# A change to a kernel

A Trainium2 kernel in raw Bass. Each change is traced through the code before it is run; then its result is given, and at the end why.

## The inputs

From the reference program:

~~~python
D_MODEL = 1024
BATCH = 1
SEQ = 512
DEPTH = 1
PLE_DIM = 256
MLA_HEADS = 4
QK_NOPE_DIM = 128
QK_ROPE_DIM = 64
QK_HEAD_DIM = QK_NOPE_DIM + QK_ROPE_DIM
V_HEAD_DIM = 128
Q_LORA_RANK = 256
KV_LORA_RANK = 128
ROPE_THETA = 10000.0
MLA_WIDTH = MLA_HEADS * V_HEAD_DIM
Q_BLOCK = 128
MLSTM_HEADS = 4
MLSTM_HEAD_DIM = 128
MLSTM_WIDTH = MLSTM_HEADS * MLSTM_HEAD_DIM
CONV_WIDTH = 4
CHUNK = 64
D_MIX = MLA_WIDTH + MLSTM_WIDTH
IN_SIZES = (Q_LORA_RANK, KV_LORA_RANK, QK_ROPE_DIM, MLSTM_WIDTH, MLSTM_WIDTH, MLSTM_WIDTH, MLSTM_WIDTH, MLSTM_HEADS, MLSTM_HEADS)
D_IN = sum(IN_SIZES)
D_FF = ((8 * D_MODEL + 3 * 256 - 1) // (3 * 256)) * 256
EPS = 1e-6
DIFF_HEADS = 4
DIFF_HEAD_DIM = 64
DIFF_WIDTH = DIFF_HEADS * 2 * DIFF_HEAD_DIM
FOX_HEADS = 8
FOX_HEAD_DIM = 64
FOX_WIDTH = FOX_HEADS * FOX_HEAD_DIM
MIX_WIDTH = DIFF_WIDTH + FOX_WIDTH
IN_COLS = 3 * DIFF_WIDTH + 3 * FOX_WIDTH + FOX_HEADS
D_FF_2 = 4 * D_MODEL
N_BUCKETS = 32
MAX_DISTANCE = 128
NEG = -1e30
def setup_inputs(seed=0):
    out = dict(first_inputs(seed))
    for name, value in second_inputs(seed + 1).items():
        if name != "x":
            out[name + "_2"] = value
    return out
def setup_inputs(seed=0):
    import zlib
    import numpy as np
    out = dict(_drawn_inputs(seed))
    spreads = {}
    factors = {'q_norm': 4.841,
     'kv_norm': 2.756,
     'conv_b': 14.835,
     'gate_bias_i': 200.0,
     'b_f_2': 48.032,
     'lam_q1_2': 200.0,
     'lam_k1_2': 4.229,
     'lam_q2_2': 120.336,
     'lam_k2_2': 21.592,
     'subln_g_2': 2.743,
     'mlstm_norm': 5.226}
    for name, (base, spread) in spreads.items():
        noise = np.random.default_rng([zlib.crc32(name.encode()), seed]).standard_normal(out[name].shape)
        drawn = base * np.exp(spread * noise) if base else spread * noise
        out[name] = __import__('jax').numpy.asarray(drawn.astype(out[name].dtype))
    for name, factor in factors.items():
        out[name] = (out[name] * factor).astype(out[name].dtype)
    return out
~~~

## The kernel

This version passes the check below. Parts that the changes do not touch are left out, as marked.

~~~python
import math
from contextlib import ExitStack
import numpy as np
import concourse.bass as bass
from concourse import mybir
F32 = mybir.dt.float32
F32R = mybir.dt.float32r
I32 = mybir.dt.int32
ALU = mybir.AluOpType
ACT = mybir.ActivationFunctionType
AXIS_X = mybir.AxisListType.X
P = 128
S = 512
ST = S // P
# ... lines 15 to 30 left out
DF_H, DF_D, FX_H, FX_D = 4, 64, 8, 64
# ... lines 32 to 77 left out
NORM_NO, SQ0, ADD0, RSTD0 = {}, {}, {}, {}
# ... lines 79 to 103 left out
HEADS = {"ml": ML_H, "mla": MLA_H, "df": DF_H, "fx": FX_H}
PER_UNIT = {"ml": (2, 1), "mla": (1, 1), "df": (2, 2), "fx": (1, 1)}
# ... lines 106 to 109 left out
FILLS = {"ml": {step: (key, 0, KD) for step, key in ((0, "mo2"), (1, "mo3"), (17, "cq0"), (18, "cq1"), (19, "ckv"), (20, "kpe"))},
         "mla": {0: ("qn1", 0, 2), 2: ("qn2", 0, 2), 4: ("qn3", 0, 2)},
         "df": (halves("dk1", 0, 1) | halves("dq2", 2, 3) | halves("dk2", 4, 5) | halves("dq3", 6, 7) | halves("dk3", 8, 9)
                | halves("fq0", 10, 11) | halves("fk0", 12, 13) | halves("gates2", 14, 15) | halves("fq1", 16, 17) | halves("fk1", 18, 19)),
         "fx": (halves("fq2", 1, 2) | halves("fk2", 4, 5) | halves("fq3", 7, 8) | halves("fk3", 10, 11)
                | eighth(0, 13) | eighth(1, 16) | eighth(2, 18) | eighth(3, 21) | eighth(4, 24) | eighth(5, 27) | eighth(6, 30) | eighth(7, 33))}
def fill_begun(a, step):
    f = FILLS[a].get(step)
    return f[0] if f and f[1] == 0 else None
def fill_ended(a, step):
    f = FILLS[a].get(step)
# ... lines 121 to 123 left out
SCORE0, EXP0, UNIT0, HEAD0 = {}, {}, {}, {}
_s = _e = _u = _h = 0
for _name in ATTN:
    SCORE0[_name], EXP0[_name], UNIT0[_name], HEAD0[_name] = _s, _e, _u, _h
    _s += HEADS[_name] * ST * PER_UNIT[_name][0]
    _e += HEADS[_name] * ST * PER_UNIT[_name][1]
    _u += HEADS[_name] * ST
    _h += HEADS[_name]
# ... lines 132 to 137 stand in the diff
PAIR_START, PAIR_COLS = (0, 3 * P), 11 * P
MIX_HI, MIX_LO, SET = 0, 8, 16
QH, QL, KH, KL, VH, VL, ROWS, SEL, BIAS = (SET + n for n in (0, 4, 8, 12, 16, 20, 24, 26, 12))
A_QPE, A_KH, A_KL, A_KPE_H, A_KPE_L, A_VH, A_VL = (SET + n for n in (8, 12, 16, 20, 21, 22, 26))
ARENA = SET + 30
# ... lines 143 to 157 left out
    return (df_tiles(h) if key[0] == "d" else FX_TILES[h])["low"]
PROB, MO, TMP, SSUM, SQ, RSTD, NTILES = 0, 4, 8, 10, 11, 13, 14
RANK_SQ = (PROB + 3, SQ + 1, MO + 2)
POS, TURNS = MO, MO + 1
# ... lines 162 to 168 stand in the diff
    h = (step - lag) // ST
    return h if step >= lag and (step - lag) % ST == 0 and h < HEADS[a] - (a == "ml") else None
def first_turn(it):
    return isinstance(it, int) and it == 0
def plan_psum(sem):
    uses, freed = {}, {}
    def use(key, bank, full, free, turns=1, step=0):
        uses[key] = (bank, freed.get(bank), full)
        freed[bank] = (free[0], free[1] + (turns - 1) * step)
# ... lines 178 to 185 left out
    def fill(key):
# ... lines 187 to 194 left out
            use(key, STAT_BANK, filled, split(key))
        elif key[:2] == "mo":
            use(key, STAT_BANK, slab(key), (sem.gate_in, int(key[2]) + 1))
        else:
# ... lines 199 to 204 stand in the diff
                stat(f"{a}{h}", sem.head_normed, tail + h)
            if fill_begun(a, step) and (a, step) not in DRAIN:
                fill(fill_begun(a, step))
        for u in range(HEADS[a] * ST):
            for j in range(per):
                n = SCORE0[a] + per * u + j
                if a == "ml" and j == 1:
                    free = (sem.gated, u + 1)
                else:
                    free = (sem.exp_done, EXP0[a] + PER_UNIT[a][1] * u + j + 1)
                use(("score", a, u, j), SCORE_BANKS[a][(per * u + j) % len(SCORE_BANKS[a])], (sem.score_ready, n + 1), free)
            n = UNIT0[a] + u
# ... lines 217 to 223 stand in the diff
        use(f"mv{t}", t, slab("mv", 3), split(f"mv{t}"))
    stat("attn_pre", sem.rstd_copied, 1)
    use("gates1", 4, slab("gates1"), (sem.gate_rows, 2))
# ... lines 227 to 232 left out
    attention("ml", 1)
# ... lines 234 to 246 left out
    attention("mla")
# ... lines 248 to 278 left out
    use(("stat", "df"), STAT_BANK, (sem.stat_ready, n + 1), (sem.root_done, n + 1))
    for t in range(ST):
        use(f"fv{t}", t + 3, slab("fv", 3), split(f"fv{t}"))
    for h in range(DF_H):
        filled = (sem.spread_ready, n + 1) if h == DF_H - 1 else (sem.df_spread, h + 1)
        use(("spread", f"df{h}"), DF_SPREAD_BANKS[h], filled, (sem.head_normed, ML_H + h + 1))
# ... lines 285 to 308 left out
    use(("last", 0), 4, (sem.part_done, 3), (sem.half_added, KD))
    use(("last", 1), 5, (sem.slab_used, NSLABS), (sem.half_added, KD + 1))
# ... lines 311 to 313 left out
class Semaphores:
    def __init__(self, new):
# ... lines 316 to 325 left out
        self.sq_done = new("sq_done")
# ... lines 327 to 355 left out
        self.exp_done = new("exp_done")
        self.gated = new("gated")
        self.probs_ready = new("probs_ready")
# ... lines 359 to 362 left out
        self.ctx_scaled = new("ctx_scaled")
        self.head_normed = new("head_normed")
        self.mix_hi = new("mix_hi")
        self.mix_lo = new("mix_lo")
# ... lines 367 to 410 left out
        self.part_done = new("part_done")
        self.group_done = new("group_done")
        self.df_spread = new("df_spread")
        self.df_stat = new("df_stat")
# ... lines 415 to 420 stand in the diff
        def sb(name, shape, dt):
            return ctx.enter_context(nc.sbuf_tensor(name, shape, dt))
        h_sb = sb("residual", [P, KD, S], F32)
        u_at = nc.sbuf_base
        u_hi, u_lo = sb("u_hi", [P, KD, S], F32R), sb("u_lo", [P, KD, S], F32R)
        arena_at = nc.sbuf_base
        arena = sb("arena", [P, ARENA, S], F32R)
        part = nc.alloc_sbuf_tensor_at("part", [P, KD, S], F32, offset=u_at + -u_at % 32)
        kept = nc.alloc_sbuf_tensor_at("kept", [P, DF_H, S], F32, offset=arena_at + -arena_at % 32 + (MIX_HI + 4) * S * 4)
        tiles_at = nc.sbuf_base
        tiles = sb("tiles", [P, NTILES, S], F32)
# ... lines 432 to 439 left out
        rowsum = sb("rowsum", [P, NEXP], F32)
        rowinv = negmax
# ... lines 442 to 447 left out
        bank = [ctx.enter_context(nc.psum_tensor(f"bank{n}", [P, S], F32)) for n in range(8)]
        ident = square[:, 0]
# ... lines 450 to 456 left out
        sem = Semaphores(lambda name: ctx.enter_context(nc.semaphore(name)))
        uses = plan_psum(sem)
        slab_loaded = [ctx.enter_context(nc.semaphore(f"slab_loaded{n}")) for n in range(2)]
        key_twice = [ctx.enter_context(nc.semaphore(f"key_twice{h}")) for h in range(DF_H)]
        fox_query_set = [ctx.enter_context(nc.semaphore(f"fox_query_set{p}")) for p in range(FX_H // 2)]
        fox_key_set = [ctx.enter_context(nc.semaphore(f"fox_key_set{p}")) for p in range(FX_H // 2)]
        fox_rows_set = [ctx.enter_context(nc.semaphore(f"fox_rows_set{h}")) for h in range(FX_H)]
        x_loaded = [ctx.enter_context(nc.semaphore(f"x_loaded{k}")) for k in range(KD)]
        def full(eng, key, it=0, step=0):
            b, _, (filled, value) = uses[key]
            eng.wait_ge(filled, at(value, it, step))
            return bank[b]
# ... lines 469 to 502 left out
        def fx_rows(h):
            return slice((h % 2) * FX_D, (h % 2 + 1) * FX_D), 4 + h // 2
        block = ctx.enter_context(nc.Block())
        @block.sync
        def _(sp):
# ... lines 508 to 521 left out
            def twice(h):
                sp.wait_ge(sem.operand_lo, SPLIT_NO[f"dk{h}"] + 1)
                for j in range(2):
                    own, other = head_rows(j), head_rows(1 - j)
                    for tile in (df_tiles(h)["k"][j], df_tiles(h)["low"][j]):
                        sp.dma_start(arena[other, tile].bitcast(F32), arena[own, tile].bitcast(F32)).then_inc(key_twice[h], 16)
            def fox_query(p):
                sp.wait_ge(sem.operand_hi, SPLIT_NO[f"fq{p}"] + 1)
                for j in range(2):
                    own = head_rows(j)
                    sp.dma_start(arena[own, FX_TILES[p]["one"][j]].bitcast(F32), arena[own, FX_TILES[p]["q"][j]].bitcast(F32)).then_inc(fox_query_set[p], 16)
            def fox_key(p):
                sp.wait_ge(sem.operand_hi, SPLIT_NO[f"fk{p}"] + 1)
                for j in range(2):
                    own, other = head_rows(j), head_rows(1 - j)
                    sp.dma_start(arena[other, FX_TILES[p]["k"][j]].bitcast(F32), arena[own, FX_TILES[p]["k"][j]].bitcast(F32)).then_inc(fox_key_set[p], 16)
            def fox_rows():
                sp.wait_ge(sem.operand_lo, SPLIT_NO["ncum"] + 1)
                for h in range(FX_H):
                    other = head_rows(1 - h % 2)
                    sp.dma_start(arena[other, FX_TILES[h // 2]["low"][h % 2]].bitcast(F32), forget_rows[other, :].bitcast(F32)).then_inc(fox_rows_set[h], 16)
# ... lines 543 to 571 left out
        def _(pool):
# ... lines 573 to 576 left out
            def sum_of_squares(name):
                for k in range(1, KD):
                    pool.wait_ge(sem.sq_done, SQ0[name] + k + 1)
# ... lines 580 to 591 left out
            for k in range(1, KD):
                pool.wait_ge(sem.sq_done, SQ0["pre_2"] + k + 1)
# ... lines 594 to 615 left out
        def _(pe):
            def claim(key):
                b, before, _ = uses[key]
                if before:
                    pe.wait_ge(*before)
                return bank[b]
# ... lines 622 to 681 left out
            def stat(name):
                o = claim(("stat", name))
                if name == "cq":
                    pe.wait_ge(sem.sq_done, SQ0[name] + 2)
# ... lines 686 to 693 left out
                if "post" in name or not ADDS[name]:
                    pe.wait_ge(sem.sq_done, SQ0[name] + SQUARES[name])
# ... lines 696 to 701 left out
            def spread(name):
# ... lines 703 to 705 left out
                for i in token_tiles(name):
                    last = pe.matmul(o[:, i * P:(i + 1) * P], rstds[:, RSTD0[name], i:i + 1].to_broadcast([P, P]), ident, start=True, stop=True)
                last.then_inc(sem.spread_ready, 1)
            def projection(key, first=0, end=KD):
                if first == 0:
                    claim(key)
# ... lines 712 to 716 left out
            def fx_fill(key, first, end):
# ... lines 718 to 721 left out
                if m == 0:
                    pe.wait_ge(sem.mix_lo, HEAD0["df"] + DF_H)
                o, slot = claim(key), arrived("out2a", m // 2)
                for k in range(KD // 2):
                    last = three(o[:, :], slab(0, slot, m % 2 * (KD // 2) + k), pair(MIX_HI + k, MIX_LO + k), k == 0, k == KD // 2 - 1)
                last.then_inc(sem.slab_used if m % 2 else sem.part_ready, 1)
            def attention(a, score, values, tail, fill=projection):
                units = HEADS[a] * ST
                for step in range(units + LAG_TAIL[a]):
                    v = step - LAG_T
# ... lines 732 to 738 stand in the diff
                        last.then_inc(sem.pT_ready, 1)
                    if step < units:
                        score(step, step // ST, step % ST)
                    v = step - LAG_PV
                    if 0 <= v < units and v % 2:
                        h, i = v // ST, v % ST
                        b, before, _ = uses[("ctx", a, h)]
                        if i == 1 and before:
                            pe.wait_ge(*before)
                        pe.wait_ge(sem.pT_lo, UNIT0[a] + v + 1)
# ... lines 749 to 767 left out
                        last.then_inc(sem.ctx_ready, 1)
                    if tail and at_head(a, step, LAG_HEAD + 1) is not None:
                        stat(f"{a}{at_head(a, step, LAG_HEAD + 1)}")
                    if tail and at_head(a, step, LAG_HEAD + 3) is not None:
# ... lines 772 to 777 stand in the diff
            tokens("mv", "mv", fresh=0, norm="attn_pre")
            features("gates1", arrived("gates1"), 0, [u(k) for k in range(KD)]).then_inc(sem.slab_used, 1)
            pe.wait_ge(sem.square_loaded, 16)
            spread("attn_pre")
# ... lines 782 to 786 left out
            o = claim("gate_cols")
# ... lines 788 to 794 left out
            pe.matmul(claim("bias")[0:DF_H, :], rel_bias, onehot, start=True, stop=True).then_inc(sem.bias_ready, 1)
            def ml_score(n, h, i):
                w = (i + 1) * P
                o = claim(("score", "ml", n, 0))
# ... lines 799 to 822 left out
            for i in range(ST):
                x = [part[:, 2, i * P:(i + 1) * P] for part in (u_hi, u_lo)]
                three(claim(f"v{i}")[:, :], x, slab(0, slot, 4, S), True, True).then_inc(sem.values_ready, 1)
# ... lines 826 to 857 left out
            pe.wait_ge(sem.mix_lo, 8)
# ... lines 859 to 951 left out
            attention("df", df_score, lambda h, j: pair(VH + j, VL + j, cols_=slice(h * P, (h + 1) * P)), False)
            def df_stats():
                o = claim(("stat", "df"))
                for h in range(DF_H):
                    pe.wait_ge(sem.sq_done, SQ0["df"] + h + 1)
# ... lines 957 to 959 left out
            def df_spreads():
                pe.wait_ge(sem.rstd_done, NORM_NO["df"] + 1)
                for h in range(DF_H):
                    o = claim(("spread", f"df{h}"))
                    for i in range(ST):
                        factor = rstds[:, RSTD0["df"] + h, i:i + 1].to_broadcast([P, P])
                        last = pe.matmul(o[:, i * P:(i + 1) * P], factor, ident, start=True, stop=True)
                    last.then_inc(sem.spread_ready if h == DF_H - 1 else sem.df_spread, 1)
            for n in range(KD // 2):
                slot = arrived("fv", n)
                for k in (2 * n, 2 * n + 1):
                    for i in range(ST):
                        o = claim(f"fv{i}") if k == 0 else bank[uses[f"fv{i}"][0]]
                        x = [part_[:, k, i * P:(i + 1) * P] for part_ in (u_hi, u_lo)]
                        last = three(o[:, :], x, slab(0, slot, (k % 2) * ST, S), k == 0, k == KD - 1)
                last.then_inc(sem.slab_used, 1)
                if n == 0:
# ... lines 977 to 982 stand in the diff
                p, j = h // 2, h % 2
                if i == 0:
                    pe.wait_ge(sem.operand_lo, SPLIT_NO[f"fk{p}"] + 1)
# ... lines 986 to 989 left out
                for queries, keys in (("q", "k"), ("one", "low")):
                    pe.matmul(o[:, 0:w], arena[:, FX_TILES[p][queries][j], i * P:w], arena[:, FX_TILES[p][keys][j], 0:w],
                              start=queries == "q", stop=False)
                pe.matmul(o[:, i * P:w], ident_r, mask_r, start=False, stop=True).then_inc(sem.score_ready, 1)
            attention("fx", fx_score, lambda h, j: pair(VH + j, VL + j, cols_=slice(h // 2 * P, (h // 2 + 1) * P)), False, fx_fill)
            pe.wait_ge(sem.mix_lo, 20)
            def ob(m, c, part_, between=None):
                s = OUT2B[m // 2]
                pe.wait_ge(sem.slab_lo, s + 1)
                o = claim(("ob", m, c))
                for k in range(KD // 2):
                    last = three(o[:, part_], slab(0, out_slot(OUT2B, m // 2), m % 2 * (KD // 2) + k), pair(MIX_HI + 4 + k, MIX_LO + 4 + k, cols_=part_), k == 0, k == KD // 2 - 1)
# ... lines 1002 to 1020 left out
            for half in range(2):
# ... lines 1022 to 1042 left out
                def down(it, tiles_=range(2), half=half):
                    for i in tiles_:
                        o = None
                        for n in range(2):
                            slot = arrived(f"down_{half}", 2 * i + n, it, 4)
                            if n == 0:
                                key = ("down", half, i)
                                free = sem.half_copied if half == 0 else sem.half_added
                                o = claim(key) if first_turn(it) else bank[uses[key][0]]
                                if not first_turn(it):
                                    pe.wait_ge(free, at(i + 1 - 2, it, 2))
# ... lines 1054 to 1078 left out
        def _(act):
            def slab_hi(s, it=0, step=0):
# ... lines 1081 to 1086 left out
                nc.scalar.activation(w_hi[:, s % 2], raw[:, s % 2], ACT.Copy).then_inc(sem.slab_hi, 1)
            def out_hi(slabs, m):
# ... lines 1089 to 1091 left out
                nc.scalar.activation(w_hi[:, out_slot(slabs, m)], raw[:, s % 2], ACT.Copy).then_inc(sem.slab_hi, 1)
            def aside_hi(s):
                act.wait_ge(slab_loaded[s % 2], (s // 2 + 1) * 16)
                nc.scalar.activation(aside(s, 0), raw[:, s % 2], ACT.Copy).then_inc(sem.slab_hi, 1)
            def operand_hi(name, dst, src, scale=1.0):
                nc.scalar.activation(dst, src, ACT.Copy, scale=scale).then_inc(sem.operand_hi, 1)
# ... lines 1098 to 1107 left out
            def square_into(name, k, src):
# ... lines 1109 to 1117 left out
                nc.scalar.activation(dst, src, ACT.Square).then_inc(sem.sq_done, 1)
            def pre_hi(r, ready, s, norm=None, gain=None, also=None):
                hi = arena if r == 2 else u_hi
                for k in range(KD):
# ... lines 1122 to 1124 left out
                    nc.scalar.activation(hi[:, k], h_sb[:, k], ACT.Copy, scale=col(gain, k) if gain else 1.0).then_inc(sem.u_hi, 1)
# ... lines 1126 to 1131 left out
            def pre_hi_by_parts(r, name, norm, gain, between):
                for c, part_ in enumerate(PARTS):
                    for k in range(KD):
                        act.wait_ge(sem.h_done, H0[name] + c * KD + k + 1)
                        nc.scalar.activation(u_hi[:, k, part_], h_sb[:, k, part_], ACT.Copy, scale=col(gain, k)).then_inc(sem.u_hi, 1)
                        between(c, k)
                        if c:
                            nc.scalar.activation(t(k), h_sb[:, k], ACT.Square).then_inc(sem.sq_done, 1)
            def rows_of_factors(name):
                nc.scalar.activation(t(RSTD), full(act, ("spread", name))[:, :], ACT.Copy).then_inc(sem.rstd_copied, 1)
# ... lines 1142 to 1146 left out
            def attention(a, softmax, head, filled=None):
                units = HEADS[a] * ST
                per = PER_UNIT[a][1]
                slots = 4
                for step in range(units + LAG_TAIL[a]):
                    v = step - LAG_EXP
                    if 0 <= v < units:
                        if a != "ml" and v >= slots:
                            act.wait_ge(sem.pT_ready, UNIT0[a] + v - slots + 1)
                        for j in range(per):
                            softmax(v, v // ST, v % ST, j)
                    v = step - LAG_T
                    if 0 <= v < units:
                        n = UNIT0[a] + v
                        w = (v % ST + 1) * P
                        o = full(act, ("pT", a, v))
                        if n >= 4:
                            act.wait_ge(sem.ctx_ready, n // 2 - 1)
                        nc.scalar.activation(transposed(0, v % ST), by_key_tile(o, w), ACT.Copy).then_inc(sem.pT_hi, 1)
                    if fill_ended(a, step - 1):
                        filled(fill_ended(a, step - 1))
                    key = fill_begun(a, step)
                    if key and key[:2] == "oa":
                        if int(key[2]) % 2 == 0:
                            slab_hi(SLAB0["out2a"] + int(key[2]) // 2)
                    elif key and a != "mla":
                        slab_hi(SLAB0[key])
                    head(step)
            def softmax_exp(a):
                def run(n, h, i, j):
                    e = EXP0[a] + PER_UNIT[a][1] * n + j
                    w = (i + 1) * P
                    act.wait_ge(sem.negmax_done, e - ML_H * ST + 1)
                    o = bank[uses[("score", a, n, j)][0]]
                    nc.scalar.activation(tiles[:, PROB + exp_slot(a, n, j), 0:w], o[:, 0:w], ACT.Exp, bias=negmax[:, e:e + 1],
                                         accum_out=rowsum[:, e:e + 1]).then_inc(sem.exp_done, 1)
                return run
# ... lines 1184 to 1234 left out
                        act.wait_ge(sem.pT_ready, UNIT0["ml"] + ML_H * ST)
# ... lines 1236 to 1245 left out
                nc.scalar.activation(tiles[:, PROB + exp_slot("ml", n, 0), 0:w], o[:, 0:w], ACT.Exp,
                                     bias=neg_m[:, i * ML_H + h:i * ML_H + h + 1]).then_inc(sem.exp_done, 1)
# ... lines 1248 to 1257 left out
                        act.wait_ge(sem.head_normed, (0 if a == "ml" else ML_H) + h + 1)
# ... lines 1259 to 1263 left out
                    act.wait_ge(sem.mix_lo, HEAD0["ml"] + h - 1)
# ... lines 1265 to 1295 left out
            def plain_head(a, rows):
                def run(step):
                    if a == "mla" and step == 2:
                        act.wait_ge(sem.head_normed, ML_H)
                        nc.scalar.activation(ar(MIX_HI + 4 + ML_H - 1), t(TMP + 1), ACT.Copy).then_inc(sem.mix_hi, 1)
                    h = at_head(a, step, LAG_HEAD)
                    if h is not None:
                        r, tile = rows(h)
                        nc.scalar.activation(arena[r, MIX_HI + tile], full(act, ("ctx", a, h))[r, :], ACT.Copy).then_inc(sem.mix_hi, 1)
                return run
            attention("mla", softmax_exp("mla"), plain_head("mla", lambda h: (slice(0, P), h)), mla_filled)
            def copy_and_square(name, norm, slabs, it):
                for i in range(2):
# ... lines 1309 to 1314 left out
                    nc.scalar.activation(t(SQ + i), o[:, :], ACT.Square).then_inc(sem.sq_done, 1)
                    nc.scalar.activation(tiles[:, m], o[:, :], ACT.Copy).then_inc(sem.out_copied, 1)
            nc.scalar.activation(root_table[:, :], col("one"), ACT.Sqrt)
            def out1(m, c, part_):
# ... lines 1319 to 1321 left out
                nc.scalar.activation(tiles[:, SQ + m % 2, part_], o[:, part_], ACT.Square).then_inc(sem.sq_done, 1)
                nc.scalar.activation(tiles[:, m, part_], o[:, part_], ACT.Copy).then_inc(sem.out_copied, 1)
# ... lines 1324 to 1344 left out
            def glu(it):
                for i in range(4):
# ... lines 1347 to 1354 left out
                    else:
                        act.wait_ge(sem.hidden_scaled, at(m + 1, it, 2))
                        nc.scalar.activation(arena[:, at(m, it, 2)], t(SQ + m), ACT.Copy).then_inc(sem.hidden_hi, 1)
# ... lines 1358 to 1372 left out
            def keep_projection(k):
                if k == 1:
                    slab_hi(SLAB0["proj"] + 1)
                for n in range(k + 1 if k else 0, min(k + 2, KD)):
                    act.wait_ge(sem.y_scaled, Y0["ffn_post"] + n + 1)
                    nc.scalar.activation(t(n), full(act, f"proj{n}")[:, :], ACT.Copy).then_inc(sem.proj_done, 1)
            pre_hi(2, lambda k: act.wait_ge(sem.h_done, H0["ffn_post"] + k + 1), SLAB0["ple"], also=keep_projection)
            def next_hi(k):
                act.wait_ge(sem.h_done, H0["ple"] + k + 1)
                nc.scalar.activation(u_hi[:, k], h_sb[:, k], ACT.Copy, scale=col("ln_attn_pre_2", k)).then_inc(sem.u_hi, 1)
                nc.scalar.activation(t(k), h_sb[:, k], ACT.Square).then_inc(sem.sq_done, 1)
# ... lines 1384 to 1421 left out
            e_row, l_row = tiles[0:FX_H, PROB + 1], tiles[0:FX_H, PROB + 2]
            nc.scalar.activation(e_row, e_row, ACT.Exp, scale=-1.0).then_inc(sem.act_step, 1)
            act.wait_ge(sem.act_step, 2)
            nc.scalar.activation(l_row, e_row, ACT.Ln, bias=cols[0:FX_H, COLS["one"]:COLS["one"] + 1]).then_inc(sem.forget_log, 1)
            for h in range(DF_H):
                act.wait_ge(sem.ctx_scaled, h + 1)
                if h >= 2:
                    act.wait_ge(sem.df_stat, h - 1)
                nc.scalar.activation(t(SQ + h % 2), kept[:, h], ACT.Square).then_inc(sem.sq_done, 1)
            slab_hi(SLAB0["fv"] + 1)
            n = NORM_NO["df"]
            o = full(act, ("stat", "df"))
            all_roots = roots[:, RSTD0["df"]:RSTD0["df"] + DF_H].rearrange("p h n -> p (h n)")
            nc.scalar.activation(all_roots, o[:, 0:DF_H * ST], ACT.Sqrt, scale=1.0 / P, bias=col("eps_down")).then_inc(sem.root_done, 1)
            act.wait_ge(sem.forget_cum, 1)
            nc.scalar.activation(forget_rows[0:FX_H, :], tiles[0:FX_H, PROB + 3], ACT.Copy)
            operand_hi("ncum", forget_rows[HALF:HALF + FX_H, :], tiles[0:FX_H, PROB + 3])
            slab_hi(SLAB0["fv"] + 2)
            for h in range(DF_H):
                act.wait_ge(sem.head_normed, ML_H + h + 1)
                nc.scalar.activation(ar(MIX_HI + h), t(TMP + h % 2), ACT.Copy).then_inc(sem.mix_hi, 1)
            slab_hi(SLAB0["fv"] + 3)
            tokens_hi("fv", VH, "pre_2")
            def fx_filled(key):
                if key[:2] != "oa":
                    projected_hi(key)
# ... lines 1448 to 1454 stand in the diff
                if m >= 2:
                    act.wait_ge(sem.ssum_done, ADD0["post_2"] + m)
                nc.scalar.activation(tiles[:, SQ + m % 2, part_], tiles[:, m, part_], ACT.Square).then_inc(sem.sq_done, 1)
            def late_ob(m):
                act.wait_ge(sem.out_summed, m + 1 + KD // 2)
                act.wait_ge(sem.ssum_done, ADD0["post_2_b"] + max(m - 5, 0))
                nc.scalar.activation(tiles[:, SQ + m % 2, LATE], tiles[:, m, LATE], ACT.Square).then_inc(sem.sq_done, 1)
# ... lines 1462 to 1492 left out
            for half in range(2):
                first = KF1 + half * HALF2
                def up(it, half=half, first=first):
                    for i in range(2):
# ... lines 1497 to 1501 left out
                        nc.scalar.activation(arena[:, at(i, it, 2)], t(SQ + i), ACT.Copy).then_inc(sem.hidden_hi, 1)
# ... lines 1503 to 1507 left out
                def down(it, tiles_=range(2), half=half):
                    for i in tiles_:
# ... lines 1510 to 1512 left out
                        if half == 0:
                            o = full(act, ("down", 0, i), it, 4)
                            nc.scalar.activation(tiles[:, m], o[:, :], ACT.Copy).then_inc(sem.half_copied, 1)
                        else:
# ... lines 1517 to 1519 left out
                            nc.scalar.activation(t(SQ + i), tiles[:, m], ACT.Square).then_inc(sem.sq_done, 1)
# ... lines 1521 to 1526 left out
            for c, (name, part_) in enumerate((("mlp_post_2", EARLY), ("mlp_post_2_b", LATE))):
                act.wait_ge(sem.half_added, KD + c)
                act.wait_ge(sem.ssum_done, ADD0["mlp_post_2"] + KD - 1)
                nc.scalar.activation(tiles[:, SQ + 1, part_], tiles[:, KD - 1, part_], ACT.Square).then_inc(sem.sq_done, 1)
                root(name, D)
        @block.vector
        def _(dve):
# ... lines 1534 to 1538 left out
            def tt(o, a, b, op):
                return nc.vector.tensor_tensor(o, a, b, op)
# ... lines 1541 to 1573 left out
            def add_square(name, k, it=0, step=0, before=0):
                dve.wait_ge(sem.sq_done, at(SQ0[name] + k + 1, it, step))
                if before or not isinstance(it, int):
                    dve.wait_ge(sem.ssum_done, at(ADD0[name] + before, it, step))
                tt(t(SSUM), t(SSUM), t(SQ + k % 2), ALU.add).then_inc(sem.ssum_done, 1)
            def add_part(name, n, m, part_):
                dve.wait_ge(sem.sq_done, SQ0[name] + n + 1)
                dve.wait_ge(sem.ssum_done, ADD0[name] + n + (not name.endswith("_b")))
                tt(tiles[:, SSUM, part_], tiles[:, SSUM, part_], tiles[:, SQ + m % 2, part_], ALU.add).then_inc(sem.ssum_done, 1)
            def add_all(name):
                for k in range(1, KD):
                    dve.wait_ge(sem.sq_done, SQ0[name] + k + 1)
                    if k > 1:
                        dve.wait_ge(sem.ssum_done, ADD0[name] + k - 1)
                    tt(t(PROB), t(PROB), t(k), ALU.add).then_inc(sem.ssum_done, 1)
# ... lines 1589 to 1591 left out
            def inverse_root(name):
                n = RSTD0[name]
                dve.wait_ge(sem.root_done, NORM_NO[name] + 1)
                if name != "df":
                    i = token_tiles(name)
                    own = slice(i[0], i[-1] + 1)
                    nc.vector.reciprocal(rstds[:, n, own], roots[:, n, own]).then_inc(sem.rstd_done, 1)
# ... lines 1599 to 1604 left out
            def pre_lo(k, r, s, norm=None, gain=None):
# ... lines 1606 to 1608 left out
                else:
                    low(arena[:, KD + k], h_sb[:, k], arena[:, k]).then_inc(sem.u_lo, 1)
# ... lines 1611 to 1616 left out
            def post_norm(name, gain, then):
                factor = rstd(name)
# ... lines 1619 to 1639 left out
            def post_norm_by_parts(name, gain, r, pre_gain, between):
                for c, part_ in enumerate(PARTS):
                    own = name + "_b" * c
                    factor = rstd(own)
# ... lines 1644 to 1670 left out
            def attention(a, normalise, maxima, head, taken, split=None):
                units = HEADS[a] * ST
                for step in range(units + LAG_TAIL[a]):
                    v = step - LAG_LO
                    if 0 <= v < units:
                        n = UNIT0[a] + v
                        w = (v % ST + 1) * P
                        dve.wait_ge(sem.pT_hi, n + 1)
                        low(transposed(1, v % ST), by_key_tile(bank[uses[("pT", a, v)][0]], w),
                            transposed(0, v % ST)).then_inc(sem.pT_lo, 1)
                    normalise(step, units)
                    key = fill_ended(a, step - 1)
                    if key and taken:
                        taken(key)
                    if maxima and step < units:
                        maxima(step)
                    if key and split:
                        split(key)
                    key = fill_begun(a, step)
                    if key and key[:2] == "oa":
                        if int(key[2]) % 2 == 0:
                            slab_lo(SLAB0["out2a"] + int(key[2]) // 2)
                    elif key and a != "mla":
                        slab_lo(SLAB0[key])
                    head(step)
            def row_maxima(a):
                per = PER_UNIT[a][1]
                def run(step):
                    w = (step % ST + 1) * P
                    for j in range(per):
                        e = EXP0[a] + per * step + j
                        o = full(dve, ("score", a, step, j))
                        nc.vector.tensor_reduce(negmax[:, e:e + 1], o[:, 0:w], AXIS_X, ALU.max,
                                                negate=True).then_inc(sem.negmax_done, 1)
                return run
            def softmax(a, normalise):
                per = PER_UNIT[a][1]
                def run(step, units):
                    v = step - LAG_NORM
                    if 0 <= v < units:
                        e = EXP0[a] + per * v
                        dve.wait_ge(sem.exp_done, e + per)
                        link(nc.vector.reciprocal(rowinv[:, e:e + per], rowsum[:, e:e + per]))
                        normalise(v, e, (v % ST + 1) * P).then_inc(sem.probs_ready, 1)
                return run
            def one_softmax(a):
                def run(v, e, w):
                    p = tiles[:, PROB + exp_slot(a, v, 0), 0:w]
                    return nc.vector.tensor_scalar(p, p, rowinv[:, e:e + 1], None, ALU.mult)
                return run
# ... lines 1721 to 1782 left out
                    dve.wait_ge(sem.pT_ready, UNIT0["ml"] + ML_H * ST - (key == "cq0"))
# ... lines 1784 to 1811 left out
                    dve.wait_ge(sem.pT_ready, UNIT0["ml"] + v - 1)
                p = tiles[:, PROB + prob_slot("ml", v), 0:w]
                stt(p, o[:, 0:w], 1.0, tiles[:, PROB + exp_slot("ml", v, 0), 0:w], ALU.mult, ALU.mult,
                    accum_out=rowsum[:, e:e + 1]).then_inc(sem.gated, 1)
# ... lines 1816 to 1821 left out
            def mix_low(a, h, r, tile, src):
                dve.wait_ge(sem.mix_hi, HEAD0[a] + h + 1)
                low(arena[r, MIX_LO + tile], src, arena[r, MIX_HI + tile]).then_inc(sem.mix_lo, 1)
            def ml_normed(h):
                factor = rstd(f"ml{h}")
# ... lines 1827 to 1869 left out
            factor = rstd("cq")
            for n in range(2):
                stt(t(PROB + n), t(PROB + n), col("q_norm", n), factor[:, :], ALU.mult, ALU.mult).then_inc(sem.rank_scaled, 1)
            factor = rstd("ckv")
# ... lines 1874 to 1906 left out
            def plain_head(a, rows_of):
                def run(step):
                    if a == "mla" and step == 1:
                        ml_normed(ML_H - 1)
                    if a == "mla" and step == 2:
                        mix_low("ml", ML_H - 1, slice(0, P), 4 + ML_H - 1, t(TMP + 1))
                    h = at_head(a, step, LAG_HEAD)
                    if h is not None:
                        r, tile = rows_of(h)
                        mix_low(a, h, r, tile, bank[uses[("ctx", a, h)][0]][r, :])
                return run
# ... lines 1918 to 1945 left out
            def hidden(m, tile, lo, first, it):
                dve.wait_ge(sem.hidden_hi, at(first + tile + 1, it, 2))
                low(arena[:, at(lo + tile, it, 2)], t(SQ + m), arena[:, at(tile, it, 2)]).then_inc(sem.hidden_lo, 1)
            def glu(it):
                for i in range(4):
# ... lines 1951 to 1959 left out
                    if i % 2 == 0:
                        if not first_turn(it):
                            dve.wait_ge(sem.hidden_lo, at(m - 1, it, 2))
                        tt(t(TMP + m), o[:, :], t(RSTD), ALU.mult).then_inc(sem.gate_scaled, 1)
                    else:
                        tt(t(SQ + m), o[:, :], t(RSTD), ALU.mult).then_inc(sem.up_scaled, 1)
                        dve.wait_ge(sem.up_scaled, at(m + 1, it, 2))
                        dve.wait_ge(sem.silu_done, at(m + 1, it, 2))
                        tt(t(SQ + m), t(SQ + m), t(TMP + m), ALU.mult).then_inc(sem.hidden_scaled, 1)
# ... lines 1969 to 1992 left out
            def ple(m):
# ... lines 1994 to 1997 left out
                tt(gate, gate, t(m), ALU.mult).then_inc(sem.ple_scaled, 1)
                dve.wait_ge(sem.ple_scaled, m + 1)
                tt(h_sb[:, m], h_sb[:, m], gate, ALU.add).then_inc(sem.h_done, 1)
# ... lines 2001 to 2010 left out
            def projected(key):
# ... lines 2012 to 2015 left out
                tt(t(TMP), o[:, :], t(RSTD), ALU.mult).then_inc(sem.projected, 1)
# ... lines 2017 to 2035 left out
                p0, p1 = (tiles[:, PROB + exp_slot("df", v, j), 0:w] for j in range(2))
# ... lines 2037 to 2039 left out
            def df_head(step):
                h = at_head("df", step, LAG_HEAD)
                if h is not None:
                    o = full(dve, ("ctx", "df", h))
                    link(nc.vector.tensor_scalar(kept[:, h], o[:, :], DOWN, CLAMP, ALU.mult, ALU.min))
                    nc.vector.tensor_scalar(kept[:, h], kept[:, h], -CLAMP, None, ALU.max).then_inc(sem.ctx_scaled, 1)
            rows = slice(0, FX_H)
            raw_f = tiles[rows, TMP + 1]
            def df_taken(key):
# ... lines 2049 to 2051 left out
                tt(raw_f, full(dve, key)[rows, :], tiles[rows, RSTD], ALU.mult).then_inc(sem.forget_in, 1)
# ... lines 2053 to 2056 left out
            dve.wait_ge(sem.ctx_ready, UNIT0["fx"] // 2)
# ... lines 2058 to 2061 left out
            nc.vector.tensor_copy(forget_rows[:, :], col("zero").to_broadcast([P, S]))
# ... lines 2063 to 2069 left out
            inverse_root("df")
            dve.wait_ge(sem.operand_hi, SPLIT_NO["ncum"] + 1)
            low(forget_rows[GATE_F_ROW:GATE_F_ROW + FX_H, :], f, forget_rows[rows, :])
            low(forget_rows[HALF + GATE_F_ROW:HALF + GATE_F_ROW + FX_H, :], f, forget_rows[rows, :]).then_inc(sem.operand_lo, 1)
            slab_lo(SLAB0["fv"] + 2)
            def df_normed(h):
                factor = full(dve, ("spread", f"df{h}"))
                stt(t(TMP + h % 2), kept[:, h], sub_gain[:, 0:1], factor[:, :], ALU.mult, ALU.mult).then_inc(sem.head_normed, 1)
            df_normed(0)
            df_normed(1)
            for h in range(DF_H):
                mix_low("df", h, slice(0, P), h, t(TMP + h % 2))
                if h + 2 < DF_H:
                    dve.wait_ge(sem.mix_lo, HEAD0["df"] + h + 1)
# ... lines 2084 to 2096 stand in the diff
                if m == 0:
                    dve.wait_ge(sem.part_kept, KD)
                tt(tiles[:, m, part_], o[:, part_], part[:, m, part_], ALU.add).then_inc(sem.out_summed, 1)
            every = slice(0, S)
# ... lines 2101 to 2142 left out
            for half in range(2):
                first = KF1 + half * HALF2
                def up(it, half=half, first=first):
                    for i in range(2):
# ... lines 2147 to 2162 left out
                        tt(t(SQ + i), t(TMP + i), t(TMP + i), ALU.mult).then_inc(sem.hidden_scaled, 1)
# ... lines 2164 to 2169 left out
                def down(it, tiles_=range(2), half=half):
                    for i in tiles_:
                        for n in range(2):
                            slab_lo(SLAB0[f"down_{half}"] + 2 * i + n, it, 4)
                        if half == 1:
                            o = full(dve, ("down", 1, i), it, 4)
                            m = at(i, it, 2)
                            tt(tiles[:, m], tiles[:, m], o[:, :], ALU.add).then_inc(sem.half_added, 1)
# ... lines 2178 to 2184 left out
            def last_sum(c, part_):
                o = full(dve, ("last", c))
                tt(tiles[:, KD - 1, part_], tiles[:, KD - 1, part_], o[:, part_], ALU.add).then_inc(sem.half_added, 1)
# ... lines 2188 to 2190 left out
            for c, (name, part_) in enumerate((("mlp_post_2", EARLY), ("mlp_post_2_b", LATE))):
                factor = rstd(name)
                for k in range(KD):
                    if c == 0 and k == 3:
                        last_sum(1, LATE)
                    stt(tiles[:, k, part_], tiles[:, k, part_], col("ln_mlp_post_2", k), factor[:, part_], ALU.mult, ALU.mult).then_inc(sem.y_scaled, 1)
                    if k not in BY_POOL:
                        dve.wait_ge(sem.y_scaled, Y0[name] + k + 1)
                        tt(h_sb[:, k, part_], h_sb[:, k, part_], tiles[:, k, part_], ALU.add).then_inc(sem.h_done, 1)
# ... lines 2200 to 2319 left out
~~~

## The check

Each version is built for the chip and then run in the instruction-level simulator with its race detector on. The run must end, and the outputs must be finite and agree with the reference within bounds. A version can fail by a data race, a semaphore race, a deadlock, NaN or inf, wrong values, a read of memory that it has not written, or a refusal by the build. The simulator fills memory that was never written with NaN and refuses most reads of bytes that still belong to an earlier tile.

## Change 1, to the kernel above

~~~diff
--- before.py
+++ after.py
@@ -132,6 +132,7 @@
 NEXP = _e
 LAG_EXP, LAG_NORM, LAG_T, LAG_LO, LAG_PV = 1, 2, 3, 4, 5
 LAG_HEAD = LAG_PV + ST
+LAG_FACTOR = LAG_HEAD - 3
 LAG_TAIL = {"ml": LAG_PV + 1, "mla": LAG_PV + 1, "df": LAG_PV + 1, "fx": LAG_PV + 1}
 DF_SPREAD_BANKS = (0, 1, 2, 7)
 CONVERT_BEFORE = {1: 7, 2: 8, 4: 9, 6: 10, 8: 11, 10: 12}
@@ -162,7 +163,7 @@
 SIN, COS = POS, TURNS
 PT_BANKS, STAT_BANK = (3, 4), 7
 SCORE_BANKS = {"ml": (0, 1, 2, 6), "mla": (0, 1, 2), "df": (0, 1, 2, 6), "fx": (0, 1, 2)}
-CTX_BANKS = {"ml": (5,), "mla": (5, 6), "df": (5,), "fx": (5, 6)}
+CTX_BANKS = {"ml": (5,), "mla": (5, 6), "df": (5,), "fx": (5,)}
 def at(n, it, per):
     return it * per + n
 def at_head(a, step, lag):
@@ -199,6 +200,9 @@
             use(key, STAT_BANK, slab(key), (sem.projected, PROJECTED.index(key) + 1))
     def attention(a, tail=None):
         per, _ = PER_UNIT[a]
+        if a == "fx":
+            for h in range(FX_H):
+                use(("factor", h), 6, (sem.fox_factor, h + 1), (sem.fox_kept, h + 1))
         for step in range(HEADS[a] * ST + LAG_TAIL[a]):
             if tail and at_head(a, step, LAG_HEAD + 1) is not None:
                 h = at_head(a, step, LAG_HEAD + 1)
@@ -217,7 +221,7 @@
             use(("pT", a, u), PT_BANKS[n % 2], (sem.pT_ready, n + 1), (sem.pT_lo, n + 1))
             if u % ST == ST - 1:
                 n = HEAD0[a] + u // ST
-                free = {"ml": (sem.sq_done, SQ0.get(f"ml{u // ST}", 0) + 1), "df": (sem.ctx_scaled, u // ST + 1)}
+                free = {"ml": (sem.sq_done, SQ0.get(f"ml{u // ST}", 0) + 1), "df": (sem.ctx_scaled, u // ST + 1), "fx": (sem.fox_scaled, u // ST + 1)}
                 use(("ctx", a, u // ST), CTX_BANKS[a][u // ST % len(CTX_BANKS[a])], (sem.ctx_ready, (UNIT0[a] + u + 1) // 2), free.get(a, (sem.mix_lo, n + 1)))
     use("lambda", 4, (sem.lambda_ready, 1), (sem.lambda_exp, 1))
     for t in range(ST):
@@ -415,6 +419,10 @@
         self.sel_set = new("sel_set")
         self.bias_near = new("bias_near")
         self.fox_query = new("fox_query")
+        self.fox_inverse = new("fox_inverse")
+        self.fox_factor = new("fox_factor")
+        self.fox_kept = new("fox_kept")
+        self.fox_scaled = new("fox_scaled")
 def build(nc, xT, pT_in, pos_in, cols_in, square_in, onehot_in, relb_in, stream, out):
     scratch = nc.dram_tensor("bias_rows", [DF_H, S], F32, kind="Internal").ap()
     with ExitStack() as ctx:
@@ -732,7 +740,10 @@
                     if 0 <= v < units:
                         i = v % ST
                         o = claim(("pT", a, v))
-                        pe.wait_ge(sem.probs_ready, UNIT0[a] + v + 1)
+                        if a == "fx":
+                            pe.wait_ge(sem.exp_done, EXP0["fx"] + v + 1)
+                        else:
+                            pe.wait_ge(sem.probs_ready, UNIT0[a] + v + 1)
                         src = PROB + prob_slot(a, v)
                         for j in range(i + 1):
                             last = pe.transpose(o[:, j * P:(j + 1) * P], tiles[:, src, j * P:(j + 1) * P], ident)
@@ -772,6 +783,8 @@
                         spread(f"{a}{at_head(a, step, LAG_HEAD + 3)}")
                     if step in FILLS[a]:
                         fill(*FILLS[a][step])
+                    if a == "fx" and at_head("fx", step, LAG_FACTOR) is not None:
+                        fox_factor(at_head("fx", step, LAG_FACTOR))
             pe.wait_ge(sem.lambda_product, 1)
             pe.matmul(claim("lambda")[:, 0:2], col("one")[0:DF_D].to_broadcast([DF_D, P]), lam_prod[0:DF_D, :], start=True,
                       stop=True).then_inc(sem.lambda_ready, 1)
@@ -977,6 +990,12 @@
                     df_stats()
                 elif n == 1:
                     df_spreads()
+            def fox_factor(h):
+                o, e = claim(("factor", h)), EXP0["fx"] + h * ST
+                pe.wait_ge(sem.fox_inverse, h + 1)
+                for i in range(ST):
+                    last = pe.matmul(o[:, i * P:(i + 1) * P], rowinv[:, e + i:e + i + 1].to_broadcast([P, P]), ident, start=True, stop=True)
+                last.then_inc(sem.fox_factor, 1)
             def fx_score(n, h, i):
                 w = (i + 1) * P
                 o = claim(("score", "fx", n, 0))
@@ -1448,7 +1467,19 @@
                     return
                 m = int(key[2])
                 nc.scalar.activation(part[:, m], full(act, key)[:, :], ACT.Copy).then_inc(sem.part_kept, 1)
-            attention("fx", softmax_exp("fx"), plain_head("fx", fx_rows), fx_filled)
+            def fox_head(step):
+                h = at_head("fx", step, LAG_FACTOR + 1)
+                if h is not None:
+                    r, tile = fx_rows(h)
+                    if h:
+                        act.wait_ge(sem.mix_lo, HEAD0["fx"] + h)
+                    nc.scalar.activation(tiles[r, TMP + 1], full(act, ("factor", h))[r, :], ACT.Copy).then_inc(sem.fox_kept, 1)
+                h = at_head("fx", step, LAG_HEAD)
+                if h is not None:
+                    r, tile = fx_rows(h)
+                    act.wait_ge(sem.fox_scaled, h + 1)
+                    nc.scalar.activation(arena[r, MIX_HI + tile], tiles[r, TMP + 1], ACT.Copy).then_inc(sem.mix_hi, 1)
+            attention("fx", softmax_exp("fx"), fox_head, fx_filled)
             nc.scalar.activation(root_table[:, :], col("one"), ACT.Sqrt)
             def ob(m, c, part_):
                 act.wait_ge(sem.out_summed, m + 1 + c * KD // 2)
@@ -2084,13 +2115,30 @@
                     df_normed(h + 2)
             slab_lo(SLAB0["fv"] + 3)
             tokens_lo("fv", VH, VL, "pre_2")
+            def fox_inverse(step, units):
+                v = step - LAG_NORM
+                if 0 <= v < units and v % ST == ST - 1:
+                    e = EXP0["fx"] + v + 1 - ST
+                    dve.wait_ge(sem.exp_done, e + ST)
+                    nc.vector.reciprocal(rowinv[:, e:e + ST], rowsum[:, e:e + ST]).then_inc(sem.fox_inverse, 1)
+            def fox_head(step):
+                h = at_head("fx", step, LAG_HEAD)
+                if h is not None:
+                    r, _ = fx_rows(h)
+                    o = full(dve, ("ctx", "fx", h))
+                    dve.wait_ge(sem.fox_kept, h + 1)
+                    tt(tiles[r, TMP + 1], o[r, :], tiles[r, TMP + 1], ALU.mult).then_inc(sem.fox_scaled, 1)
+                h = at_head("fx", step, LAG_HEAD + 1)
+                if h is not None:
+                    r, tile = fx_rows(h)
+                    mix_low("fx", h, r, tile, tiles[r, TMP + 1])
             def fx_taken(key):
                 if key[:2] != "oa":
                     projected(key)
             def fx_split(key):
                 if key[:2] != "oa":
                     projected_lo(key)
-            attention("fx", softmax("fx", one_softmax("fx")), row_maxima("fx"), plain_head("fx", fx_rows), fx_taken, fx_split)
+            attention("fx", fox_inverse, row_maxima("fx"), fox_head, fx_taken, fx_split)
             clear_sum("post_2")
             def ob(m, c, part_):
                 o = full(dve, ("ob", m, c))
~~~

### Trace

1. The diff, hunk by hunk.
- `LAG_FACTOR = LAG_HEAD - 3` = 9 - 3 = 6. `LAG_TAIL` is unchanged context, so `"fx"` stays `LAG_PV + 1` = 6.
- `CTX_BANKS["fx"]` goes from (5, 6) to (5,).
- The plan gives ("factor", h) bank 6, filled by `fox_factor`, freed by `fox_kept`.
- The fx ctx use is freed by `fox_scaled` instead of `mix_lo`.
- Four new semaphores appear.
- The PE transpose for fx waits on `exp_done` instead of `probs_ready`.
- PE calls `fox_factor` at the end of a step, and the function is defined (a matmul of broadcast `rowinv` against `ident`).
- ACT `fox_head` copies the factor into `tiles[r, TMP + 1]`, and later copies that tile into `MIX_HI`.
- DVE gets `fox_inverse`, and a `fox_head` with the multiply and a delayed `mix_low`. The per-unit softmax normalisation leaves.

2. Step numbers for head h of fx. Units = 8 * 4 = 32. `fox_inverse` fires for v = 4h+3 at step 4h+5. PE `fox_factor` fires at 4h+6. The ACT factor copy is at lag 7, step 4h+7. The multiply and the ACT `mix_hi` copy are at lag 9, step 4h+9. `mix_low` is at lag 10, step 4h+10.

3. Does `rowinv = negmax` destroy a bias still to be read? For h=0 the DVE waits `exp_done >= EXP0+4`, so exps 0 to 3, the readers of those four bias columns, are complete. For h=7 it waits for EXP0+32. The columns rewritten are only e..e+3, and row maxima of later units write other columns. The `rowsum` columns are ordered by that same wait.

4. Is the probability tile ready and kept for the transpose? PE waits `exp_done >= EXP0+v+1`, the exp of unit v. The old code normalised in place at `exp_slot` and transposed from `prob_slot`, so both name one tile. ACT reuses a slot only after `pT_ready >= UNIT0+v-4+1`, meaning unit v-4 has been transposed. The DVE writer between them is gone. Unit 0, unit 16 and unit 31 follow the same formula.

5. Factor arithmetic. The matmul gives o[m, q] = sum over k of rowinv[k] * ident[k, q] = rowinv[q], one query per column, on every row. Four blocks of 128 columns fill one bank, each its own start/stop group. The context has queries on columns, so multiplying it by this factor equals normalising the probabilities by row. The operands are SBUF in and PSUM out, which PE may use.

6. Bank 6 within fx. Scores use 0, 1, 2; pT uses 3, 4; ctx uses 5; fills go to `STAT_BANK` 7 by the printed branches. Factor 0 waits for the previous owner through `claim`, and factor h+1 waits `fox_kept >= h+1`, which ACT raised at step 4h+7, ahead of PE step 4h+10. The lone overlap candidate was the old second ctx bank, and it has been taken out.

7. Bank 5 with one slot: can PE block? PE opens ctx h+1 when v = 4h+5, at step 4h+10, waiting `fox_scaled >= h+1`. DVE raises that at step 4h+9 after `full(ctx)` and `fox_kept >= h+1`. ctx h finishes at PE step 4h+3+5 = 4h+8, and the factor was issued at 4h+6. Neither needs PE step 4h+10, so this order makes progress.

8. Reuse of `TMP + 1`. ACT's copy for head h at step 4h+7 waits `mix_lo >= HEAD0["fx"]+h`, which is `mix_low` of head h-1 at DVE step 4h+6. ACT's own `mix_hi` read for h-1 is ahead of that `mix_low`, which waits on `mix_hi`. For h=0 the previous printed readers are df's `mix_low` and ACT copies. The first factor chain comes through a DVE instruction issued after them, and VectorE's queue is strict FIFO; issue order alone does not prove completion. Head 3's df `mix_low` is followed by fx operand work on DVE and the intervening `operand_lo` waits on PE, so no exposure is shown.

9. Multiply operands: one PSUM tensor, one SBUF tensor, same half of partitions `r`. The Trainium skill's PSUM page allows VectorE one PSUM tensor input, so this is legal. The SBUF output aliases its SBUF input element for element.

10. Last trips of the loop. `for step in range(units + LAG_TAIL[a])` with 32 + 6 gives steps 0 to 37. The multiply for h=7 is at 28+9 = 37, inside. ACT's `mix_hi` copy for h=7 is also at 37, inside. `mix_low` for h=7 needs 28+10 = 38, outside. Does another step catch it? `at_head` demands (step - 10) % 4 == 0; step 34 yields h=6, while 35, 36 and 37 yield None. So `mix_low` runs for h=0..6 only.

11. Is there a flush after the loop? After `attention("fx", fox_inverse, ...)` the next lines in the hunk are `clear_sum("post_2")` and `def ob`, printed contiguously. Neither is a `mix_low` for head 7. In the old `plain_head` it ran at lag 9, step 37, so the old loop covered it.

12. Who waits for it? After its fx attention PE executes `pe.wait_ge(sem.mix_lo, 20)`. Counts: ml 4, mla 4 (matching the earlier wait for 8), df 4 (the `HEAD0["df"] + DF_H` wait for 12), fx 8, total 20. With seven from fx the value is 19. PE stops there and never issues the `ob` matmuls. DVE's `full(dve, ("ob", m, c))` then waits on PE, so DVE cannot supply the increment later.

13. Other removed increments: `probs_ready` no longer rises in fx, whose only printed waiter moved to `exp_done`. Left-out lines may hold others; no printed one depends on it.

14. Weighing. The scaling itself, the bank plan and the slot reuse hold on the printed lines. The certain fault is the delayed `mix_low` falling one step past the loop: `mix_lo` should stop at 19 with PE waiting for 20, on every schedule. The data-race question around `TMP + 1` at h=0 is only a faint possibility. The forecast is a hang.

Verdict before the run: it deadlocks (chance of passing: 3 in 100).

### Result

The version deadlocked.

~~~text
DeadlockException: Deadlock detected!
simulate(): machine quiescent with 19 timeline(s) still parked — deadlock:
  core 0 I-10087: parked on SemWait { wait: SyncWait { sync_type: semaphore, id: 193, ant_name: Some("rest_ready"), wait_mode: sem_ge_imm, wait_value: Some(1), wait_reg: None }, receive_overhead_ns: 11 }
  core 0 I-10695: parked on SemWait { wait: SyncWait { sync_type: semaphore, id: 101, ant_name: Some("slab_lo"), wait_mode: sem_ge_reg, wait_value: None, wait_reg: Some("SP_tmp_210") }, receive_overhead_ns: 0 }
  core 0 I-332: parked on SemWait { wait: SyncWait { sync_type: semaphore, id: 121, ant_name: Some("y_scaled"), wait_mode: sem_ge_imm, wait_value: Some(41), wait_reg: None }, receive_overhead_ns: 35 }
  core 0 I-4803: parked on SemWait { wait: SyncWait { sync_type: semaphore, id: 150, ant_name: Some("mix_lo"), wait_mode: sem_ge_imm, wait_value: Some(20), wait_reg: None }, receive_overhead_ns: 12 }
[cut]
~~~

## Trying a fix

Steps 10 to 12 found this fault. The `mix_lo` line's `wait_value: Some(20)` is the PE wait after fx attention, left at 19. The printed `rest_ready` 1, `slab_lo` and `y_scaled` 41 waits are likely downstream; the list is cut. The loop must reach step 38.

~~~diff
--- before.py
+++ after.py
@@ -134,5 +134,5 @@
 LAG_HEAD = LAG_PV + ST
 LAG_FACTOR = LAG_HEAD - 3
-LAG_TAIL = {"ml": LAG_PV + 1, "mla": LAG_PV + 1, "df": LAG_PV + 1, "fx": LAG_PV + 1}
+LAG_TAIL = {"ml": LAG_PV + 1, "mla": LAG_PV + 1, "df": LAG_PV + 1, "fx": LAG_PV + 2}
 DF_SPREAD_BANKS = (0, 1, 2, 7)
 CONVERT_BEFORE = {1: 7, 2: 8, 4: 9, 6: 10, 8: 11, 10: 12}
~~~

With a tail of 7, fx runs steps 0 to 38, and step 38 gives `at_head` h=7 at lag 10. Its `mix_low` waits for the `mix_hi` raised at step 37 and brings `mix_lo` to 20. On PE and ACT the extra step does nothing: units end earlier, lag 6 would name head 8, and no printed fill is there. The remaining risk is a hidden `probs_ready` waiter in left-out lines, or a race on `TMP + 1` that the hang hid. Chance of passing: 87 in 100.

The patched version passed the check.

The run confirms that `mix_lo` reaches 20; the patched version was not run on a chip. The patch cures the fault and gives up nothing of the change. "The loop must reach step 38" is too strong: a `mix_low` for head 7 placed after DVE's `attention("fx", ...)` call would also supply the increment. That the other parked waits were downstream was a guess at left-out lines; the pass fits it.

## Why change 1 failed

The rule comes from the code and the message: a wait for a fixed count cannot end when no remaining instruction can supply the last increment. Before the change, `plain_head` ran `mix_low` at `LAG_HEAD`, inside the loop, so the tail of `LAG_PV + 1` sufficed. The Trainium skill's page on debugging hangs lists an unsatisfiable semaphore wait among the causes of a hang, so a chip would hang too (not run).

The trace in hindsight. The forecast of a hang was right, and by the real cause; steps 10 to 12 decided it. Step 8 left the first reuse of `TMP + 1` after df partly resting on left-out lines and on issue order. The patched version leaves those lines as they were and passed the race detector, which settles that doubt for the simulator only. The bank 5, bank 6 and probability-slot lines are likewise unchanged in it. Step 13 allowed for unprinted waiters on `probs_ready`; the patched version did not hang on any.

To carry over. When work in a software-pipelined loop is moved to a later step, compute the last head's step against the loop's final step, and compare the total of its semaphore increments with the next fixed wait value.
